# A change to a kernel

A Trainium2 kernel in raw Bass. Each change is traced through the code before it is run; then its result is given, and at the end why.

## The inputs

From the reference program:

~~~python
D_MODEL = 2048
BATCH = 1
SEQ = 512
DEPTH = 1
DEC_BATCH = 1
DEC_SEQ = 32
PAST_LEN = 1024
CHUNK = 64
Q_BLOCK = 128
D_MIX = D_MODEL
ATT_WIDTH = D_MIX // 2
ML_WIDTH = D_MIX - ATT_WIDTH
ATT_HEADS = 8
ATT_DV = ATT_WIDTH // ATT_HEADS
ATT_DQK = ATT_DV // 2
ML_HEADS = 8
ML_DK = ML_WIDTH // ML_HEADS
ML_DV = ML_WIDTH // ML_HEADS
CONV_W = 4
D_FF = 4 * D_MODEL
EPS = 1e-6
N_IN = 3 * ATT_WIDTH + 4 * ML_WIDTH + 2 * ML_HEADS
kernel_name = 'hymba_diffattn_mlstm_stream_step'
_drawn_inputs = setup_inputs
def setup_inputs(seed: int = 0) -> dict:
    key = jax.random.key(seed)
    ks = jax.random.split(key, 24)
    nrm = lambda kk, shape, s: s * jax.random.normal(kk, shape, jnp.float32)
    b_gates = jnp.concatenate([nrm(ks[12], (DEPTH, ML_HEADS), 0.1),
                               3.0 + nrm(ks[13], (DEPTH, ML_HEADS), 0.1)], axis=-1)
    return {
        'x_prompt': nrm(ks[0], (BATCH, SEQ, D_MODEL), 1.0),
        'x_sample': nrm(ks[1], (DEC_BATCH, DEC_SEQ, D_MODEL), 1.0),
        'cache_k': nrm(ks[2], (DEPTH, DEC_BATCH, PAST_LEN, ATT_HEADS, 2 * ATT_DQK), 1.0),
        'cache_v': nrm(ks[3], (DEPTH, DEC_BATCH, PAST_LEN, ATT_HEADS, ATT_DV), 1.0),
        'state_C': nrm(ks[4], (DEPTH, DEC_BATCH, ML_HEADS, ML_DK, ML_DV), 0.1),
        'state_n': nrm(ks[5], (DEPTH, DEC_BATCH, ML_HEADS, ML_DK), 0.1),
        'state_m': nrm(ks[6], (DEPTH, DEC_BATCH, ML_HEADS), 0.5),
        'state_conv': nrm(ks[7], (DEPTH, DEC_BATCH, CONV_W - 1, 2 * ML_WIDTH), 1.0),
        'norm1_w': 1.0 + nrm(ks[8], (DEPTH, D_MODEL), 0.02),
        'w_in': nrm(ks[9], (DEPTH, D_MODEL, N_IN), D_MODEL ** -0.5),
        'conv_w': nrm(ks[10], (DEPTH, CONV_W, 2 * ML_WIDTH), CONV_W ** -0.5),
        'conv_b': nrm(ks[11], (DEPTH, 2 * ML_WIDTH), 0.02),
        'b_gates': b_gates,
        'q_norm_w': 1.0 + nrm(ks[14], (DEPTH, ATT_DQK), 0.02),
        'k_norm_w': 1.0 + nrm(ks[15], (DEPTH, ATT_DQK), 0.02),
        'lambda_qk': nrm(ks[16], (DEPTH, 4, ATT_DQK), 0.1),
        'att_norm_w': 1.0 + nrm(ks[17], (DEPTH, ATT_DV), 0.02),
        'ml_norm_w': 1.0 + nrm(ks[18], (DEPTH, ML_DV), 0.02),
        'w_out': nrm(ks[19], (DEPTH, D_MIX, D_MODEL), D_MIX ** -0.5),
        'norm2_w': 1.0 + nrm(ks[20], (DEPTH, D_MODEL), 0.02),
        'w_up': nrm(ks[21], (DEPTH, D_MODEL, D_FF), D_MODEL ** -0.5),
        'w_down': nrm(ks[22], (DEPTH, D_FF, D_MODEL), D_FF ** -0.5),
    }
def setup_inputs(seed=0):
    import zlib
    import numpy as np
    out = dict(_drawn_inputs(seed))
    spreads = {}
    factors = {'q_norm_w': 5.559,
     'k_norm_w': 3.015,
     'att_norm_w': 5.625,
     'ml_norm_w': 8.0,
     'norm2_w': 3.427}
    for name, (base, spread) in spreads.items():
        noise = np.random.default_rng([zlib.crc32(name.encode()), seed]).standard_normal(out[name].shape)
        drawn = base * np.exp(spread * noise) if base else spread * noise
        out[name] = __import__('jax').numpy.asarray(drawn.astype(out[name].dtype))
    for name, factor in factors.items():
        out[name] = (out[name] * factor).astype(out[name].dtype)
    return out
~~~

## The kernel

This version passes the check below. Parts that the changes do not touch are left out, as marked.

~~~python
from contextlib import ExitStack
import concourse.bass as bass
from concourse import mybir
D_MODEL, SEQ, DEC, PAST = 2048, 512, 32, 1024
HEADS, DK, DQK = 8, 128, 64
D_FF = 4 * D_MODEL
CONV_W = 4
EPS = 1e-6
LAM_INIT = 0.2
P = 128
T = SEQ + DEC
HB = T // 2
# ... lines 13 to 43 left out
AW = 1280
# ... lines 45 to 47 left out
BIG = 1e30
# ... lines 49 to 82 left out
def build(nc, xT, wstream, smalls, kcT, vc, c0, yT, k_out, v_out, st_out, m_out, conv_out):
    f32, f32r, bf16 = mybir.dt.float32, mybir.dt.float32r, mybir.dt.bfloat16
    ALU, ACT, AX = mybir.AluOpType, mybir.ActivationFunctionType, mybir.AxisListType
    ctx = ExitStack()
    with ctx:
        def sb(name, shape, dt=f32):
            return ctx.enter_context(nc.sbuf_tensor(name, shape, dt))
        def sem(name):
            return ctx.enter_context(nc.semaphore(name))
        res = sb("res", [P, KT, T])
        act_hi = sb("act_hi", [P, KT, T], f32r)
        act_lo = sb("act_lo", [P, KT, T], f32r)
        w_raw = sb("w_raw", [P, 4, QW])
        w_hi = sb("w_hi", [P, 4, QW], f32r)
        w_lo = sb("w_lo", [P, 4, QW], f32r)
        sm = sb("sm", [P, S_ALL])
        ident = sb("ident", [P, P])
        ones_r = sb("ones_r", [P, P], f32r)
        ones = ones_r[:].bitcast(f32)
        rstd = sb("rstd", [P, T])
        with nc.sbuf_tensor("sq_lo", [P, 2, T], f32r) as sq_lo:
            pass
        tmp = [sb(f"tmp{i}", [P, T]) for i in range(4)]
        acc = tmp[3]
        eps_col = sb("eps_col", [P, 1])
        psum = ctx.enter_context(nc.psum_tensor("psum", [P, 8, 512], f32))
        def group(slot):
            return psum[:, 2 * slot:2 * slot + 2, 0:HB]
        def out_slot(g):
            return (U_OUT + g) % 2 if g < KT else (2, 3, 1, 0)[g % 4]
        pp = psum[:, 4:8, :]
        rows_dram = nc.dram_tensor("gate_rows", [3, HEADS, T], f32, kind="Internal").ap()
        raw_loaded = [sem(f"raw_loaded{i}") for i in range(4)]
        hi_ready, lo_ready = sem("hi_ready"), sem("lo_ready")
        quarter_done = sem("quarter_done")
        out_taken = sem("out_taken")
        smalls_loaded, consts_ready = sem("smalls_loaded"), sem("consts_ready")
        x_loaded = [sem(f"x_loaded{i}") for i in range(8)]
        x_hi, x_sq, x_lo, x_acc = sem("x_hi"), sem("x_sq"), sem("x_lo"), sem("x_acc")
        norm_done, rstd_ready, acc_clear = sem("norm_done"), sem("rstd_ready"), sem("acc_clear")
        stored = sem("stored")
        def flat(ap):
            return ap.rearrange("p a b -> p (a b)")
        def two(ap):
            return ap.rearrange("p (a b) -> p a b", a=2)
        phase_a = ExitStack()
        with phase_a:
            def sa(name, shape, dt=f32):
                return phase_a.enter_context(nc.sbuf_tensor(name, shape, dt))
            k_raw, q_raw, v_T = sa("k_raw", [P, T]), sa("q_raw", [P, T]), sa("v_T", [P, T])
            mk_u, mq_u = sa("mk_u", [P, UW]), sa("mq_u", [P, UW])
            mv_T, mo_T = sa("mv_T", [P, T]), sa("mo_T", [P, T])
            k_T = sa("k_T", [P, T])
            k_split = sa("k_split", [P, 2, SEQ], f32r)
            q_s = sa("q_s", [P, 2 * DEC])
            mk_T, mq_T = sa("mk_T", [P, CW]), sa("mq_T", [P, CW])
            v_tok, kw_tok = sa("v_tok", [P, NCH + 1, DK]), sa("kw_tok", [P, NCH + 1, DK])
            v_aug = sa("v_aug", [P, NCH + 1, DK + 1])
            with nc.sbuf_tensor("big_r", [P, 3, AW], f32r) as big_r:
                pass
            big = sa("big", [P, 3, AW])
# ... lines 144 to 150 stand in the diff
            decay = sa("decay", [P, T])
            wi_row, en_row = sa("wi_row", [P, T]), sa("en_row", [P, T])
            squares = (tmp[0], tmp[1], decay, wi_row)
            state = sa("state", [P, NCH + 1, DK + 1])
            c0_sb = sa("c0_sb", [P, DK + 1])
            den, den_hi, den_lo = big[:, 0, 0:T], big_r[:, 2, 0:T], big_r[:, 0, 0:T]
            kc_sb, vc_sb = sa("kc_sb", [P, PAST + DEC]), sa("vc_sb", [P, PAST // P, DK])
            att_T = mk_T[:, 0:T]
            s_out = big[0:64, 1, PAST + DEC:PAST + DEC + DK]
            neg_max, sums, inv = sa("neg_max", [P, 2, NCH]), sa("sums", [P, 2, NCH]), sa("inv", [P, 2, NCH])
            s_max, s_sum, s_inv = sa("s_max", [64, 1]), sa("s_sum", [64, 1]), sa("s_inv", [64, 1])
# ... lines 162 to 168 stand in the diff
                                                sa("neg_lam", [P, 1]), sa("lam_sel", [64, 1]))
            lam_p = kw_tok[:, 0, :].rearrange("p (a d) -> p a d", a=2)
            m_end, nm_end = sa("m_end", [HEADS, 2]), sa("nm_end", [HEADS, NCH + 1])
            gates = [flat(big[:, :, :])[0:GR, i * T:(i + 1) * T] for i in range(7)]
            zero_row = tmp[2][0:HEADS, :]
            gate_taken, gates_raw, gates_lf, gates_scan = sem("gate_taken"), sem("gates_raw"), sem("gates_lf"), sem("gates_scan")
            gates_exp, cols_done, cols_ready = sem("gates_exp"), sem("cols_done"), sem("cols_ready")
            rows_stored, rows_loaded, cache_loaded, c0_loaded = (sem("rows_stored"), sem("rows_loaded"),
# ... lines 177 to 183 stand in the diff
            tok_done, tok_act, decay_sum, decay_ready = (sem("tok_done"), sem("tok_act"),
                                                                  sem("decay_sum"), sem("decay_ready"))
            scores_done, max_ready, probs_ready, weights_ready = (sem("scores_done"), sem("max_ready"),
                                                                  sem("probs_ready"), sem("weights_ready"))
            at_done, at_ready, pt_ready, pv_done = sem("at_done"), sem("at_ready"), sem("pt_ready"), sem("pv_done")
            att_ready, state_ready, s_scores_done, s_max_ready = (sem("att_ready"), sem("state_ready"),
                                                                  sem("s_scores_done"), sem("s_max_ready"))
            den_abs, den_ready = sem("den_abs"), sem("den_ready")
            den_hi_ready, den_lo_ready = sem("den_hi_ready"), sem("den_lo_ready")
            s_exp_ready, s_probs_ready, h_done, h_ready, h_sq = (sem("s_exp_ready"), sem("s_probs_ready"), sem("h_done"),
                                                                 sem("h_ready"), sem("h_sq"))
            s_pt_done, s_pt_ready, s_pv_done, s_out_ready, ml_rstd, o_exp = (
                sem("s_pt_done"), sem("s_pt_ready"), sem("s_pv_done"), sem("s_out_ready"), sem("ml_rstd"), sem("o_exp"))
            silu_den, silu_sig, o_den, o_sig = sem("silu_den"), sem("silu_sig"), sem("o_den"), sem("o_sig")
            comb_done, s_att_ready, att_sq, att_ms_done, att_rstd = (sem("comb_done"), sem("s_att_ready"), sem("att_sq"),
                                                                     sem("att_ms_done"), sem("att_rstd"))
            mix_ready, mix_hi, mix_lo, x_reloaded = sem("mix_ready"), sem("mix_hi"), sem("mix_lo"), [sem(f"x_reloaded{t}") for t in range(KT)]
            dve_self, act_self, post_self, post_dve = sem("dve_self"), sem("act_self"), sem("post_self"), sem("post_dve")
            up_relu, up_hi, up_sq, up_lo, down_taken = sem("up_relu"), sem("up_hi"), sem("up_sq"), sem("up_lo"), sem("down_taken")
            def head_steps(eng, prologue, both):
                prologue(Step(0))
                both(Step(1), Step(0))
                with eng.Fori(0, HEADS // 2 - 1) as i:
                    both(Step(2, 2, i), Step(1, 2, i))
                    both(Step(3, 2, i), Step(2, 2, i))
            def ffn_steps(eng, step):
                with eng.Fori(0, NBLK // 2 - 1) as i:
                    step(Step(0, 2, i))
                    step(Step(1, 2, i))
                step(Step(NBLK - 2))
            phase_a.close()
            hid_hi = sb("hid_hi", [P, 2, BLOCK, T], f32r)
            hid_lo = sb("hid_lo", [P, 2, BLOCK, T], f32r)
            block = ctx.enter_context(nc.Block())
            @block.sync
            def _(sp):
                for q in range(4):
                    sp.dma_start(w_raw[:, q, :], wstream[q]).then_inc(raw_loaded[q], 16)
                    for i in (2, 3, 4, 5, 6, 7)[2 * q:2 * q + 2]:
                        sp.dma_start(res[:, 2 * i:2 * i + 2, :], xT[:, 2 * i:2 * i + 2, :]).then_inc(x_loaded[i], 16)
                with sp.Fori(0, QUARTERS // 4 - 1) as i:
                    for q in range(4):
                        sp.wait_ge(lo_ready, i * 4 + (q + 1))
                        sp.dma_start(w_raw[:, q, :],
                                     wstream[bass.ds(i * 4 + (q + 4), 1)].rearrange("a p n -> p (a n)")
                                     ).then_inc(raw_loaded[q], 16)
            @block.gpsimd
            def _(pool):
                n = [0]
                def const(ins):
                    n[0] += 1
                    ins.then_inc(consts_ready, 1)
                    pool.wait_ge(consts_ready, n[0])
                const(nc.gpsimd.memset(ones, 1.0))
                const(nc.gpsimd.memset(ident[:], 0.0))
                const(nc.gpsimd.memset(blk_r[:].bitcast(f32), 1.0))
                const(nc.gpsimd.memset(comb[:], 0.0))
                const(nc.gpsimd.memset(causal[:], 0.0))
                const(nc.gpsimd.memset(early_q[:], 0.0))
                const(nc.gpsimd.memset(late_row[:], 0.0))
                const(nc.gpsimd.memset(q_s[:], 0.0))
                const(nc.gpsimd.memset(mk_u[:, 0:PAD], 0.0))
                const(nc.gpsimd.memset(mq_u[:, 0:PAD], 0.0))
                const(nc.gpsimd.memset(v_aug[:, :, DK:DK + 1], 1.0))
                const(nc.gpsimd.memset(acc[:], 0.0))
                const(nc.gpsimd.memset(zero_row, 0.0))
                const(nc.gpsimd.memset(lam_sel[0:32, :], 1.0))
                const(nc.gpsimd.memset(eps_col[:], EPS))
                const(nc.gpsimd.affine_select(out=ident[:], in_=ident[:], compare_op=ALU.not_equal, fill=1.0,
                                              base=0, pattern=[[-1, P]], channel_multiplier=1))
                const(nc.gpsimd.memset(blk_r[0:64, 64:128].bitcast(f32), 0.0))
                const(nc.gpsimd.memset(blk_r[64:128, 0:64].bitcast(f32), 0.0))
                const(nc.gpsimd.affine_select(out=causal[:], in_=causal[:], compare_op=ALU.is_ge, fill=BIG,
# ... lines 257 to 264 stand in the diff
                def dma_after_waits(dst, src, done):
                    pool.wait_ge(smalls_loaded, 16)
                    pool.dma_start(dst, src).then_inc(done, 16)
                def load_head(p, first):
                    if not first:
                        pool.wait_ge(s_scores_done, p.v)
                    dma_after_waits(kc_sb[:, 0:PAST], kcT[bass.ds(p.v, 1)].rearrange("a p n -> p (a n)"), cache_loaded)
                    if not first:
                        pool.wait_ge(smalls_loaded, 16)
                        pool.wait_ge(s_pv_done, p.v)
                        pool.wait_ge(h_done, p.v)
                        pool.wait_ge(h_ready, p.v)
                    pool.dma_start(vc_sb[:], vc[bass.ds(p.v, 1)].rearrange("a p t n -> p (a t) n")).then_inc(cache_loaded, 16)
                    pool.dma_start(c0_sb[:], c0[bass.ds(p.v, 1)].rearrange("a p n -> p (a n)")).then_inc(c0_loaded, 16)
                    for r, row in enumerate((decay, wi_row, en_row)):
                        pool.dma_start(row[:], rows_dram[r, bass.ds(p.v, 1), :].to_broadcast([P, T])).then_inc(rows_loaded, 16)
# ... lines 281 to 286 stand in the diff
                                    state[:, NCH - 1:NCH + 1, :], st_stored)
                def prologue(h):
                    pool.wait_ge(gates_exp, 1)
                    pool.dma_start(rows_dram[0], gates[4][0:HEADS, :]).then_inc(rows_stored, 16)
                    pool.dma_start(rows_dram[1], gates[6][0:HEADS, :]).then_inc(rows_stored, 16)
                    pool.dma_start(rows_dram[2], tmp[0][0:HEADS, :]).then_inc(rows_stored, 16)
                    pool.dma_start(m_out, m_end[:]).then_inc(stored, 16)
                    pool.wait_ge(rows_stored, 48)
                    load_head(Step(0), True)
                def both(h, p):
                    store_head(p)
                    load_head(h, False)
                def reload(n_):
                    pool.wait_ge(mix_lo, n_ + 1)
                    pool.dma_start(res[:, SPLIT[n_], :], xT[:, SPLIT[n_], :]).then_inc(x_reloaded[SPLIT[n_]], 16)
                head_steps(pool, prologue, both)
                for n_ in range(EARLY):
                    reload(n_)
                store_head(Step(HEADS - 1))
                for n_ in range(EARLY, KT):
                    reload(n_)
                for j in range(KT):
                    if j == 0:
                        pool.wait_ge(acc_clear, 1)
                    pool.wait_ge(x_sq, KT + j + 1)
                    nc.gpsimd.tensor_tensor(acc[:], acc[:], tmp[j % 3][:], ALU.add).then_inc(x_acc, 1)
                    pool.wait_ge(x_acc, KT + j + 1)
                pool.dma_start(conv_out, conv_sb[:]).then_inc(stored, 16)
                def square(t, slot):
                    pool.wait_ge(up_relu, (t + 1).v)
                    if not (t.reg is None and t.first < 2):
                        pool.wait_ge(up_lo, (t + (-1)).v)
                    nc.gpsimd.tensor_tensor(tmp[2 + slot][:], tmp[slot][:], tmp[slot][:], ALU.mult).then_inc(up_sq, 1)
                for t in range(BLOCK):
                    square(Step(t), t % 2)
                def step(b):
                    for t in range(BLOCK):
                        square((b + 1) * BLOCK + t, t % 2)
                ffn_steps(pool, step)
                pool.wait_ge(kv_stored, 16 * 2 * HEADS)
                pool.wait_ge(st_stored, 16 * HEADS)
                for m in range(KT):
                    pool.wait_ge(down_taken, (NBLK - 1) * KT + m + 1)
                    pool.dma_start(yT[:, m, :], res[:, m, :]).then_inc(stored, 16)
                pool.wait_ge(stored, 16 * (KT + 2))
            @block.tensor
            def _(pe):
                def passes(out, w_slot, col, m, x_hi_t, x_lo_t, start, stop):
                    for n_, (w, x) in enumerate(((w_hi, x_hi_t), (w_hi, x_lo_t), (w_lo, x_hi_t))):
                        for half in range(2):
                            last = nc.tensor.matmul(out[0:m, half, :], w[:, w_slot, col:col + m],
                                                    x[:, half * HB:(half + 1) * HB],
                                                    start=start and n_ == 0, stop=stop and n_ == 2)
                    return last
                def unit(u, m=P, x_ready=None, pieces=(None, None), taken=True, slot=None):
                    out = group(u.mod(2) if slot is None else slot)
                    if taken:
                        pe.wait_ge(out_taken, (u + (-1)).v)
                    for q in range(4):
                        pe.wait_ge(lo_ready, (u * 4 + (q + 1)).v)
                        for k in range(4):
                            t = 4 * q + k
                            if x_ready is not None:
                                pe.wait_ge(x_ready, t + 1)
                            last = passes(out, q, k * P, m, act_hi[:, t, :], act_lo[:, t, :], t == 0, t == KT - 1)
                        last.then_inc(quarter_done, 1)
                        if q == 1 and pieces[0]:
                            pieces[0]()
                        if q == 3 and pieces[1]:
                            pieces[1]()
                def sum_rows(w, parts, bank):
                    for half in range(2):
                        for n_, src in enumerate(parts):
                            last = nc.tensor.matmul(pp[:, bank + half, 0:HB], w, src[:, half * HB:(half + 1) * HB],
                                                    start=n_ == 0, stop=n_ == len(parts) - 1)
                    return last
                def post(p):
                    def ms_qk():
                        pe.wait_ge(qk_sq_lo, (p + 1).v)
                        sum_rows(blk_r[:], (k_sq_hi, sq_lo[:, 0, :]), 0)
                        sum_rows(blk_r[:], (q_sq_hi, sq_lo[:, 1, :]), 2).then_inc(qk_ms_done, 1)
                    def to_tokens():
                        pe.wait_ge(silu_ready, (p + 1).v)
                        pe.wait_ge(qk_rstd, (p + 1).v)
                        for n_, (src, at0) in enumerate(((v_T, SEQ), (mk_T, CS), (mv_T, SEQ))):
                            for c in range(NCH):
                                nc.tensor.transpose(pp[:, n_, c * P:(c + 1) * P], src[:, c * P:(c + 1) * P], ident[:])
                            last = nc.tensor.transpose(pp[0:DEC, 3, n_ * P:(n_ + 1) * P], src[:, at0:at0 + DEC], ident[:])
                        last.then_inc(tok_done, 1)
# ... lines 376 to 392 stand in the diff
                            last.then_inc(scores_done, 1)
                        return piece
                    def transpose_weights():
                        pe.wait_ge(probs_ready, (p * 2 + 2).v)
                        for c in range(NCH):
                            nc.tensor.matmul(pp[:, 3, c * P:(c + 1) * P], mk_T[:, c * P:(c + 1) * P],
                                             mq_T[:, c * P:(c + 1) * P], start=True, stop=True)
                        nc.tensor.matmul(pp[0:DEC, 2, SAMPLE_KQ - P:SAMPLE_KQ], mk_T[:, CS:CW], mq_T[:, CW - P:CW],
                                         start=True, stop=True)
                        pe.wait_ge(weights_ready, (p + 1).v)
                        for j in range(NCH):
                            for i in range(j, NCH):
                                o = ATO[j] + (i - j) * P
                                last = nc.tensor.transpose(pp[:, o // 512, o % 512:o % 512 + P],
                                                           prob[0][:, OFF[i] + j * P:OFF[i] + (j + 1) * P], ident[:])
                        last.then_inc(at_done, 1)
                    def values():
                        pe.wait_ge(at_ready, (p + 1).v)
                        pe.wait_ge(pt_ready, (p + 1).v)
                        for j in range(NCH):
                            nc.tensor.matmul(pp[:, 0, j * P:SEQ], v_tok[:, j, :], at[:, ATO[j]:ATO[j] + SEQ - j * P],
                                             start=(j == 0), stop=(j == NCH - 1))
                        for c in range(NCH):
                            o = c * (DK + 1) if c < 3 else 512
                            nc.tensor.matmul(pp[:, 1 + o // 512, o % 512:o % 512 + DK + 1], kw_tok[:, c, :], v_aug[:, c, :],
                                             start=True, stop=True)
                        nc.tensor.matmul(pp[:, 2, DK + 1:2 * (DK + 1)], kw_tok[0:DEC, NCH, :], v_aug[0:DEC, NCH, :],
                                         start=True, stop=True).then_inc(pv_done, 1)
                    def sample_scores():
                        pe.wait_ge(att_ready, (p + 1).v)
                        pe.wait_ge(state_ready, (p + 1).v)
                        pe.wait_ge(cache_loaded, ((p + 1) * 32).v)
                        for b in range(3):
                            last = nc.tensor.matmul(pp[0:64, b, 0:SB], q_s[:], kc_sb[:, b * SB:(b + 1) * SB],
                                                    start=True, stop=True)
                        last.then_inc(s_scores_done, 1)
                    def mlstm():
                        pe.wait_ge(s_exp_ready, (p + 1).v)
                        for c in range(NCH):
                            o = pp[:, 0, c * P:(c + 1) * P]
                            if c:
                                nc.tensor.matmul(o, state[:, c - 1, 0:DK], mq_T[:, c * P:(c + 1) * P], start=True, stop=False)
                            nc.tensor.matmul(o, v_aug[:, c, 0:DK], decay[:, c * P:(c + 1) * P], start=(c == 0), stop=True)
                        o = pp[:, 1, 0:P]
                        nc.tensor.matmul(o, c0_sb[:, 0:DK], mq_T[:, CW - P:CW], start=True, stop=False)
                        nc.tensor.matmul(o, v_aug[0:DEC, NCH, 0:DK], decay[0:DEC, T - P:T], start=False, stop=True)
                        pe.wait_ge(den_lo_ready, (p + 1).v)
                        sum_rows(ones_r[:], (den_hi, den_lo), 2).then_inc(h_done, 1)
                    def sample_transpose():
                        pe.wait_ge(consts_ready, N_CONSTS)
                        pe.wait_ge(s_probs_ready, (p + 1).v)
                        pe.wait_ge(den_abs, (p + 1).v)
                        for j in range(PAST // P):
                            nc.tensor.transpose(pp[:, 2, j * 64:(j + 1) * 64], s_prob[:, j * P:(j + 1) * P], ident[0:64, 0:64])
                        nc.tensor.transpose(pp[0:DEC, 3, 0:64], s_prob[:, PAST:PAST + DEC], ident[0:64, 0:64]).then_inc(s_pt_done, 1)
                    def sample_values():
                        pe.wait_ge(s_pt_ready, (p + 1).v)
                        pe.wait_ge(h_sq_lo, (p + 1).v)
                        for j in range(PAST // P):
                            nc.tensor.matmul(pp[0:64, 2, 0:DK], s_pt[:, j * 64:(j + 1) * 64], vc_sb[:, j, :],
# ... lines 453 to 556 left out
            def _(act):
# ... lines 558 to 620 left out
                def post(p):
# ... lines 622 to 630 left out
                    def s0():
                        if not (p.reg is None and p.first == 0):
                            act.wait_ge(mix_ready, (p * 2).v)
                        for src, whole, high in ((k_raw, tmp[0], k_sq_hi), (q_raw, tmp[1], q_sq_hi)):
# ... lines 635 to 646 left out
                    def s1():
# ... lines 648 to 653 left out
                        for m in range(2):
                            h = slice(64 * m, 64 * m + 64)
                            nc.scalar.activation(q_hi[h, m, :], q_raw[h, 0:SEQ], ACT.Copy)
                            last = nc.scalar.activation(k_split[h, m, :], k_T[h, 0:SEQ], ACT.Copy)
                        last.then_inc(qk_hi, 1)
# ... lines 659 to 823 left out
            def _(dve):
# ... lines 825 to 829 left out
                def split(q):
# ... lines 831 to 834 left out
                    nc.vector.tensor_tensor(w_lo[:, slot, :], w_raw[:, slot, :], w_hi[:, slot, :].bitcast(f32),
                                            ALU.subtract).then_inc(lo_ready, 1)
                def x_tile(k):
                    dve.wait_ge(x_hi, k + 1)
                    nc.vector.scalar_tensor_tensor(out=act_lo[:, k, :], in0=res[:, k, :], scalar=sm[:, S_N1 + k:S_N1 + k + 1],
                                                   in1=act_hi[:, k, :].bitcast(f32), op0=ALU.mult, op1=ALU.subtract
# ... lines 841 to 864 left out
                link(nc.vector.scalar_tensor_tensor(out=neg_lam[:], in0=lam4[:, 3:4], scalar=-LAM_INIT, in1=lam4[:, 2:3],
                                                    op0=ALU.add, op1=ALU.subtract))
# ... lines 867 to 874 left out
                def gates_scan_stage():
                    z, b, g, M, m = (gates[i][0:HEADS, :] for i in (1, 3, 0, 4, 5))
                    dve.wait_ge(gates_lf, 1)
                    link(nc.vector.scalar_tensor_tensor(out=z, in0=z, scalar=0.0, in1=gates[2][0:HEADS, :],
                                                        op0=ALU.min, op1=ALU.subtract))
# ... lines 880 to 884 left out
                def gates_max_stage():
                    z, b, g, M, m = (gates[i][0:HEADS, :] for i in (1, 3, 0, 4, 5))
                    link(nc.vector.tensor_tensor(g, g, b, ALU.subtract))
# ... lines 888 to 896 left out
                OUTS = {K_: k_raw, Q_: q_raw, V_: v_T, MV: mv_T, MO: mo_T}
                def evac(h, n_):
# ... lines 899 to 902 left out
                    if n_ == K_ and not (h.reg is None and h.first == 0):
                        dve.wait_ge(qk_lo, h.v)
# ... lines 905 to 916 left out
                    nc.vector.tensor_tensor(dst[:, CS + PAD:UW], src[:, 1, SEQ - HB:HB], rstd[:, SEQ:T], ALU.mult).then_inc(out_taken, 1)
                def post(p):
                    k_links = [0]
                    def own(ins):
                        k_links[0] += 1
                        ins.then_inc(post_dve, 1)
                        dve.wait_ge(post_dve, (p * DVE_LINKS + k_links[0]).v)
                    def conv(u, out, tile):
                        wcol = sm[:, S_CW:S_CB].rearrange("p (c j) -> p c j", j=CONV_W)
                        for j in range(CONV_W):
                            w = wcol[:, bass.ds((p + tile).v, 1), j:j + 1].rearrange("p a j -> p (a j)")
                            if j == 0:
                                own(nc.vector.tensor_scalar(out[:], u[:, 0:CW], w, sm[:, bass.ds((p + (tile + S_CB)).v, 1)],
                                                            ALU.mult, ALU.add))
                            else:
                                i = nc.vector.scalar_tensor_tensor(out=out[:], in0=u[:, j:j + CW], scalar=w, in1=out[:],
                                                                   op0=ALU.mult, op1=ALU.add)
                                if j < CONV_W - 1:
                                    own(i)
                                else:
                                    i.then_inc(conv_ready, 1)
                        c = bass.ds((p + tile).v, 1)
                        nc.vector.tensor_copy(conv_sb[:, c, 0, :].rearrange("p a j -> p (a j)"), u[:, SEQ:CS])
                        nc.vector.tensor_copy(conv_sb[:, c, 1, :].rearrange("p a j -> p (a j)"), u[:, UW - PAD:UW])
                    def s0():
                        dve.wait_ge(out_taken, (p * PER_HEAD + (U_HEAD + PER_HEAD)).v)
                        conv(mk_u, mk_T, HEADS)
                        conv(mq_u, mq_T, 0)
                        dve.wait_ge(sq_ready, (p + 1).v)
                        square_lo(0, k_sq_hi)
                        square_lo(1, q_sq_hi).then_inc(qk_sq_lo, 1)
                    def square_lo(i, high):
                        return nc.vector.tensor_tensor(sq_lo[:, i, :], tmp[i][:], high.bitcast(f32), ALU.subtract)
                    def silu_one(e, n_):
                        dve.wait_ge(conv_exp, (p * 2 + n_).v)
                        nc.vector.tensor_scalar(e[:], e[:], 1.0, LN_MAX, ALU.add, ALU.min).then_inc(silu_den, 1)
                    def silu(e, out, scale, n_):
                        dve.wait_ge(silu_sig, (p * 2 + n_).v)
                        nc.vector.scalar_tensor_tensor(out=out[:, 0:SEQ], in0=out[:, 0:SEQ], scalar=scale, in1=e[:, 0:SEQ],
                                                       op0=ALU.mult, op1=ALU.mult)
                        return nc.vector.scalar_tensor_tensor(out=out[:, CS:CW], in0=out[:, CS:CW], scalar=scale,
                                                              in1=e[:, SEQ:T], op0=ALU.mult, op1=ALU.mult)
                    def s0b():
                        silu_one(tmp[2], 1)
                        silu_one(tmp[3], 2)
                        silu(tmp[2], mk_T, DK ** -0.5, 1)
                        silu(tmp[3], mq_T, 1.0, 2).then_inc(silu_ready, 1)
                    def s1():
                        dve.wait_ge(qk_rstd, (p + 1).v)
                        nc.vector.scalar_tensor_tensor(out=k_T[:], in0=k_raw[:], scalar=sm[:, S_KN:S_KN + 1], in1=tmp[0][:],
                                                       op0=ALU.mult, op1=ALU.mult)
                        nc.vector.scalar_tensor_tensor(out=kc_sb[:, PAST:], in0=k_raw[:, SEQ:T], scalar=sm[:, S_KN:S_KN + 1],
                                                       in1=tmp[0][:, SEQ:T], op0=ALU.mult, op1=ALU.mult)
                        nc.vector.scalar_tensor_tensor(out=q_raw[:], in0=q_raw[:], scalar=qn8[:], in1=tmp[1][:],
                                                       op0=ALU.mult, op1=ALU.mult).then_inc(qk_ready, 1)
                        dve.wait_ge(qk_ready, (p + 1).v)
                        nc.vector.tensor_copy(q_s[0:64, 0:DEC], q_raw[0:64, SEQ:T])
                        own(nc.vector.tensor_copy(q_s[64:128, DEC:2 * DEC], q_raw[64:128, SEQ:T]))
                        decay_exponents()
                        dve.wait_ge(qk_hi, (p + 1).v)
# ... lines 977 to 983 stand in the diff
                    def decay_exponents():
                        dve.wait_ge(rows_loaded, ((p + 1) * 48).v)
                        for c in range(NCH):
                            nc.vector.tensor_tensor(decay[:, c * P:(c + 1) * P], decay[:, c * P:(c + 1) * P], causal[:], ALU.add)
                        nc.vector.tensor_tensor(decay[:, SEQ:T], decay[:, SEQ:T], causal[:, 0:DEC], ALU.add).then_inc(decay_sum, 1)
                    def maxima(m):
                        dve.wait_ge(scores_done, (p * 2 + (m + 1)).v)
                        for i in range(NCH):
                            last = nc.vector.tensor_reduce(neg_max[:, m, i:i + 1], pp[:, i, 0:(i + 1) * P], axis=AX.X,
                                                           op=ALU.max, negate=True)
                        last.then_inc(max_ready, 1)
                    def s3():
                        maxima(0)
                    def s4():
                        maxima(1)
                        dve.wait_ge(probs_ready, (p * 2 + 1).v)
                        own(nc.vector.reciprocal(inv[:, 0, :], sums[:, 0, :]))
                        for i in range(NCH):
                            s = slice(OFF[i], OFF[i] + (i + 1) * P)
                            last = nc.vector.tensor_scalar(prob[0][:, s], prob[0][:, s], inv[:, 0, i:i + 1], None, ALU.mult)
                        own(last)
                        dve.wait_ge(probs_ready, (p * 2 + 2).v)
                        own(nc.vector.reciprocal(inv[:, 1, :], sums[:, 1, :]))
                        own(nc.vector.tensor_scalar(inv[:, 1, :], inv[:, 1, :], neg_lam[:], None, ALU.mult))
                        for i in range(NCH):
                            s = slice(OFF[i], OFF[i] + (i + 1) * P)
                            last = nc.vector.scalar_tensor_tensor(out=prob[0][:, s], in0=prob[1][:, s], scalar=inv[:, 1, i:i + 1],
                                                                  in1=prob[0][:, s], op0=ALU.mult, op1=ALU.add)
                        last.then_inc(weights_ready, 1)
                    def s5():
                        dve.wait_ge(at_done, (p + 1).v)
                        dve.wait_ge(decay_ready, (p + 1).v)
                        nc.vector.tensor_copy(at[:, 1024:AW], pp[:, 2, 0:256])
                        nc.vector.tensor_tensor(decay[:, 0:SEQ], pp[:, 3, :], decay[:, 0:SEQ], ALU.mult)
                        nc.vector.tensor_tensor(decay[0:DEC, SEQ:T], pp[0:DEC, 2, SAMPLE_KQ - DEC:SAMPLE_KQ], decay[0:DEC, SEQ:T],
                                                ALU.mult).then_inc(pt_ready, 1)
                    def s6():
                        dve.wait_ge(pv_done, (p + 1).v)
                        dve.wait_ge(c0_loaded, ((p + 1) * 16).v)
                        if not (p.reg is None and p.first == 0):
                            dve.wait_ge(st_stored, (p * 16).v)
                        own(nc.vector.tensor_copy(state[:, 0, :], pp[:, 1, 0:DK + 1]))
                        for c in range(1, NCH):
                            src = pp[:, 1, c * (DK + 1):(c + 1) * (DK + 1)] if c < 3 else pp[:, 2, 0:DK + 1]
                            own(nc.vector.scalar_tensor_tensor(out=state[:, c, :], in0=state[:, c - 1, :],
                                                               scalar=wi_row[:, (c + 1) * P - 1:(c + 1) * P], in1=src,
                                                               op0=ALU.mult, op1=ALU.add))
                        nc.vector.scalar_tensor_tensor(out=state[:, NCH, :], in0=c0_sb[:], scalar=wi_row[:, T - 1:T],
                                                       in1=pp[:, 2, DK + 1:2 * (DK + 1)], op0=ALU.mult, op1=ALU.add)
                        nc.vector.tensor_tensor(mq_T[:, P:SEQ], mq_T[:, P:SEQ], wi_row[:, P:SEQ], ALU.mult)
                        nc.vector.tensor_tensor(mq_T[:, CS:CW], mq_T[:, CS:CW], wi_row[:, SEQ:T], ALU.mult).then_inc(state_ready, 1)
                        dve.wait_ge(state_ready, (p + 1).v)
                        own(nc.vector.tensor_scalar(den[:, SEQ:T], mq_T[:, CS:CW], c0_sb[:, DK:DK + 1], None, ALU.mult))
                        nc.vector.tensor_tensor(den[0:DEC, SEQ:T], den[0:DEC, SEQ:T], decay[0:DEC, SEQ:T], ALU.add)
                        nc.vector.tensor_copy(den[:, 0:P], decay[:, 0:P])
                        for c in range(1, NCH):
                            s = slice(c * P, (c + 1) * P)
                            last = nc.vector.scalar_tensor_tensor(out=den[:, s], in0=mq_T[:, s], scalar=state[:, c - 1, DK:DK + 1],
                                                                  in1=decay[:, s], op0=ALU.mult, op1=ALU.add)
                        last.then_inc(den_ready, 1)
                    def s7():
                        dve.wait_ge(den_hi_ready, (p + 1).v)
                        nc.vector.tensor_tensor(den_lo, den, den_hi.bitcast(f32), ALU.subtract).then_inc(den_lo_ready, 1)
# ... lines 1047 to 1105 left out
                def split_mix(n_):
                    t = SPLIT[n_]
                    dve.wait_ge(mix_hi, n_ + 1)
                    nc.vector.tensor_tensor(act_lo[:, t, :], res[:, t, :], act_hi[:, t, :].bitcast(f32),
                                            ALU.subtract).then_inc(mix_lo, 1)
                def mlp_in(j):
                    t = MLP_TILES[j]
                    dve.wait_ge(x_hi, KT + j + 1)
                    nc.vector.scalar_tensor_tensor(out=act_lo[:, t, :], in0=res[:, t, :], scalar=sm[:, S_N2 + t:S_N2 + t + 1],
                                                   in1=act_hi[:, t, :].bitcast(f32), op0=ALU.mult, op1=ALU.subtract
# ... lines 1116 to 1157 left out
                def hidden_lo(t, k, parity):
                    dve.wait_ge(up_hi, (t + 1).v)
                    dve.wait_ge(up_sq, (t + 1).v)
                    nc.vector.tensor_tensor(hid_lo[:, parity, k, :], tmp[2 + k % 2][:], hid_hi[:, parity, k, :].bitcast(f32),
                                            ALU.subtract).then_inc(up_lo, 1)
# ... lines 1163 to 1195 left out
def kernel(x_prompt, x_sample, cache_k, cache_v, state_C, state_n, state_m, state_conv,
# ... lines 1197 to 1262 left out
    def side(s):
        t = slice(0, SEQ) if s == 0 else slice(SEQ, T)
# ... lines 1265 to 1267 left out
~~~

## The check

Each version is built for the chip and then run in the instruction-level simulator with its race detector on. The run must end, and the outputs must be finite and agree with the reference within bounds. A version can fail by a data race, a semaphore race, a deadlock, NaN or inf, wrong values, a read of memory that it has not written, or a refusal by the build. The simulator fills memory that was never written with NaN and refuses most reads of bytes that still belong to an earlier tile.

## Change 1, to the kernel above

~~~diff
--- before.py
+++ after.py
@@ -144,7 +144,8 @@
             prob = [big[:, 0, :], big[:, 1, :]]
             at = big[:, 2, :]
             q_hi = big_r[:, 2, 0:2 * SEQ].rearrange("p (m t) -> p m t", m=2)
-            q_lo = big_r[:, 1, 0:SEQ]
+            q_lo = big_r[:, 1, 0:2 * SEQ].rearrange("p (m t) -> p m t", m=2)
+            q_lo_zero = big[:, 1, 0:2 * SEQ].rearrange("p (m t) -> p m t", m=2)
             k_sq_hi, q_sq_hi, sq_hi = (big_r[:, i, 0:T] for i in (1, 2, 0))
             s_prob = big[0:64, 1, 0:PAST + DEC]
             s_pt = big[:, 2, 0:9 * 64]
@@ -162,7 +163,7 @@
             blk_r = sa("blk_r", [P, P], f32r)
             comb = sa("comb", [64, DEC])
             causal = sa("causal", [P, P])
-            late_row, early_q = sa("late_row", [1, P], bf16), sa("early_q", [1, P], bf16)
+            late_row, early_q = sa("late_row", [P, P], bf16), sa("early_q", [P, P], bf16)
             g_col, ws_col = sa("g_col", [P, NCH + 1, HEADS]), sa("ws_col", [P, NCH + 1, HEADS])
             conv_sb = sa("conv_sb", [P, 2 * HEADS, 2, PAD])
             qn8, an8, lam4, neg_lam, lam_sel = (sa("qn8", [P, 1]), sa("an8", [P, 1]), sa("lam4", [P, 4]),
@@ -177,7 +178,7 @@
                                                                  sem("cache_loaded"), sem("c0_loaded"))
             lam_sum, lam_exp = sem("lam_sum"), sem("lam_exp")
             kv_stored, st_stored = sem("kv_stored"), sem("st_stored")
-            qk_hi, qk_lo = sem("qk_hi"), sem("qk_lo")
+            qk_hi, qk_lo, q_lo_cleared = sem("qk_hi"), sem("qk_lo"), sem("q_lo_cleared")
             qk_sq_lo, h_sq_lo, att_sq_lo = sem("qk_sq_lo"), sem("h_sq_lo"), sem("att_sq_lo")
             sq_ready, conv_ready, conv_exp = sem("sq_ready"), sem("conv_ready"), sem("conv_exp")
             qk_ms_done, qk_rstd, qk_ready, silu_ready = sem("qk_ms_done"), sem("qk_rstd"), sem("qk_ready"), sem("silu_ready")
@@ -257,8 +258,8 @@
                                               base=0, pattern=[[1, P]], channel_multiplier=-1))
                 const(nc.gpsimd.affine_select(out=comb[:], in_=comb[:], compare_op=ALU.not_equal, fill=1.0,
                                               base=0, pattern=[[-1, DEC]], channel_multiplier=1))
-                const(nc.gpsimd.memset(early_q[:, 0:64], 1.0))
-                const(nc.gpsimd.memset(late_row[:, 64:128], -BIG))
+                const(nc.gpsimd.memset(early_q[0:1, 0:64], 1.0))
+                const(nc.gpsimd.memset(late_row[0:1, 64:128], -BIG))
                 const(nc.gpsimd.affine_select(out=comb[:], in_=comb[:], compare_op=ALU.not_equal, fill=1.0,
                                               base=-DEC, pattern=[[-1, DEC]], channel_multiplier=1))
                 assert n[0] == N_CONSTS, n
@@ -281,6 +282,8 @@
                 def store_head(p):
                     pool.wait_ge(qk_ready, (p + 1).v)
                     dma_after_waits(k_out[bass.ds(p.v, 1)].rearrange("a p n -> p (a n)"), k_T[:], kv_stored)
+                    nc.gpsimd.memset(q_lo_zero[64:128, 0, :], 0.0)
+                    nc.gpsimd.memset(q_lo_zero[0:64, 1, :], 0.0).then_inc(q_lo_cleared, 1)
                     pool.dma_start(v_out[bass.ds(p.v, 1)].rearrange("a p n -> p (a n)"), v_T[:]).then_inc(kv_stored, 16)
                     pool.wait_ge(state_ready, (p + 1).v)
                     dma_after_waits(st_out[bass.ds(p.v, 1)].rearrange("a s p n -> p (a s) n"),
@@ -376,17 +379,17 @@
                     def scores(m):
                         def piece():
                             if m == 0:
+                                pe.wait_ge(q_lo_cleared, (p + 1).v)
                                 pe.wait_ge(qk_lo, (p + 1).v)
                                 pe.wait_ge(tok_act, (p + 1).v)
                             else:
                                 pe.wait_ge(probs_ready, (p * 2 + 1).v)
                             for i in range(NCH):
                                 w = (i + 1) * P
-                                h = slice(64 * m, 64 * m + 64)
                                 n = max(w, 2 * P)
                                 nc.tensor.matmul(pp[:, i, 0:n], q_hi[:, m, i * P:(i + 1) * P], k_split[:, m, 0:n],
                                                  start=True, stop=False, skip_group_check=True)
-                                nc.tensor.matmul(pp[:, i, 0:n], q_lo[h, i * P:(i + 1) * P], k_split[h, m, 0:n],
+                                nc.tensor.matmul(pp[:, i, 0:n], q_lo[:, m, i * P:(i + 1) * P], k_split[:, m, 0:n],
                                                  start=False, stop=False, skip_group_check=True)
                                 last = nc.tensor.matmul(pp[:, i, w - P:w], early_q[:], late_row[:],
                                                         start=False, stop=True, skip_group_check=True)
@@ -977,7 +980,7 @@
                         for m in range(2):
                             h, other = slice(64 * m, 64 * m + 64), slice(64 - 64 * m, 128 - 64 * m)
                             nc.vector.tensor_copy(q_hi[other, m, :], q_hi[h, m, :].bitcast(f32))
-                            nc.vector.tensor_tensor(q_lo[h, :], q_raw[h, 0:SEQ], q_hi[h, m, :].bitcast(f32), ALU.subtract)
+                            nc.vector.tensor_tensor(q_lo[h, m, :], q_raw[h, 0:SEQ], q_hi[h, m, :].bitcast(f32), ALU.subtract)
                             last = nc.vector.tensor_tensor(k_split[other, m, :], k_T[h, 0:SEQ], k_split[h, m, :].bitcast(f32),
                                                            ALU.subtract)
                         last.then_inc(qk_lo, 1)
~~~

### Trace

1. The diff, hunk by hunk.
- `q_lo` grows from [128, 512] to a [128, 2, 512] view of row 1 of `big_r`; `q_lo_zero` is its f32 view through `big`.
- `late_row` and `early_q` go from [1, 128] to [128, 128] bf16.
- A semaphore `q_lo_cleared` is added.
- Two constant memsets are confined to partition 0.
- `store_head` gains two Pool memsets and one increment.
- `scores` gains a wait and loses `h`; its second matmul now contracts 128 partitions.
- DVE writes `q_lo[h, m, :]`.

2. Space and addresses. `q_lo` occupies columns 0 to 1023 of a 1280-column row, so it stays inside. The `with ... as big_r: pass` followed by `big` of the same [128, 3, 1280] 4-byte shape puts both names on the same bytes, and the `prob`, `den` and `den_hi` views already rest on that. The SBUF page in the Trainium skill counts bytes per partition, so a [1, 128] bf16 tensor and a [128, 128] one both cost 256 bytes per partition when reserved. No growth arises. One semaphore joins roughly 125 against the 256 on the core, of which some are reserved.

3. Are all of `early_q` and `late_row` written before the matmul reads 128 partitions? `memset(early_q[:], 0.0)` and `memset(late_row[:], 0.0)` now cover every partition. `early_q[0:1, 0:64]` becomes 1 and `late_row[0:1, 64:128]` becomes -1e30 later. Each `const` waits for its own increment, so the overwrite follows the zero. The call count stays equal to `N_CONSTS`. The product is 1 × -1e30 from partition 0 plus 127 zero products: the same mask, applied to rows 0 to 63 and columns 64 to 127 of the diagonal block. Closed.

4. Is `q_lo` fully written? For m = 0, DVE writes partitions 0:64 of columns 0:512 and Pool writes 64:128. For m = 1, DVE writes 64:128 of columns 512:1024 and Pool writes 0:64. The four rectangles tile the region and do not overlap, so DVE and Pool need no order between themselves. Zero through the f32 name is the same bits as f32r zero, and `blk_r` is initialised in that way. Both memsets are SBUF writes starting at partition 64 or 0, with 64 partitions, which Pool can make.

5. Values. `q_hi[:, m]` holds q_hi in both halves; `k_split[:, m]` holds k_hi in `h` and k_lo in `other`. The first matmul gives q_hi·k_hi + q_hi·k_lo. The second gives q_lo·k_hi + 0·k_lo. All k_lo values are finite and written before `qk_lo`. The sum equals the old one.

6. Does PE wait for all writers? `pe.wait_ge(q_lo_cleared, (p + 1).v)` needs 1 at head 0, 5 at head 4, 8 at head 7. `store_head` increments once a head, on the second memset only. Does that cover the first? The two memsets use Q7 cores 4-7 and 0-3. The GPSIMD page in the Trainium skill warns that consecutive Pool instructions are no barrier between cores, while an instruction's completion joins all eight cores and idle ones still answer. The PSUM page calls the GpSimd queue strict FIFO. A core that owes work to the first memset reaches its answer to the second after its share of the first. That supports the second increment standing for both, with a little residue over whether landing is covered for an idle core.

7. Can the memset hit live bytes of row 1? `k_sq_hi` is row 1, columns 0:544, in use from `s0`. Pool first passes `pool.wait_ge(qk_ready, (p + 1).v)`. DVE raises that after `qk_rstd`, which is downstream of `sum_rows(blk_r[:], (k_sq_hi, ...))` by the names `qk_ms_done` and `qk_rstd`; ACT's lines for it are left out. DVE's own `square_lo` read precedes in its queue and is waited for by PE through `qk_sq_lo`. So the square's readers are finished.

8. The former head's `prob[1]` and `s_prob` cover the same columns. ACT's `s0` begins with `act.wait_ge(mix_ready, (p * 2).v)`, and `qk_ready` of head p lies after it, so p = 1 waits for both mix results of head 0. `s_out` starts at column 1056 and is untouched. Gate rows in flat columns 1280 to 2303 (part of gate 2, gate 3 and part of 4) are read before head 0: Pool itself waits `rows_stored` 48 after copying gate 4. Some readers of the others stand in left-out lines, but `prob[1]` and `k_sq_hi` writes already follow them in the chain.

9. After scores, does ACT overwrite row 1 too early? `prob[1]` for m = 1 follows the second `scores_done`. During m = 0 the exponentials go to row 0. Columns 512:1024 of row 1 stay intact until `scores(1)` has read them. The next memset waits for the next `qk_ready`. Race closed.

10. Deadlock: does Pool reach the memset before PE needs it? Head 0: `prologue` loads head 0, then `both` calls `store_head(0)`, whose `qk_ready` ≥ 1 precedes scores. A middle head, 4: before `store_head(4)` Pool runs `load_head(4)`, which waits `s_scores_done`, `s_pv_done`, `h_done` and `h_ready` ≥ 4, all events of heads 0 to 3. None needs scores of head 4. The increment comes before `state_ready`, which does depend on scores, so that order is right.

11. Head 7 differs: `for n_ in range(EARLY): reload(n_)` precedes `store_head(Step(HEADS - 1))`. Each `reload` waits `mix_lo` ≥ n_ + 1, raised by DVE's `split_mix(n_)`. Should DVE place any early split after a step of head 7 that needs its scores, PE would wait for `q_lo_cleared` 8, Pool for `mix_lo`, DVE for PE. The calls of `split_mix` and the value of `EARLY` are left out. The name and position suggest splits of earlier heads' tiles ahead of head 7's store, but they do not show whether those precede `s3`. No printed line makes the cycle; none excludes it.

12. Weighing. Values, coverage and reuse of row 1 close. The riskiest new access is the Pool memset into row 1, closed by `pool.wait_ge(qk_ready, (p + 1).v)` and the new PE wait. The one open place is the last head's order on Pool, a possible hang that rests on unseen lines. The forecast is a pass, with deadlock as the main alternative.

Verdict before the run: it passes the check (chance of passing: 66 in 100).

### Result

The version read memory that it had not written, or went out of bounds.

~~~text
RuntimeError: Attempt to read data for sbuf tensor big_r (id: 37) accessed memory that's potentially conflicting with
  - big (line 131, 
~~~

## Trying a fix

The message says that a read through `big_r` (id 37) met bytes that conflict with `big`; `line 131` belongs to `big`, and the rest is cut. The two names share bytes, and the simulator refuses most reads under one name of bytes last written under the other. The added `q_lo_zero` is a view of `big`: Pool clears [64:128, 0] and [0:64, 1] through it. DVE then fills only the complementary rectangles through `big_r`. In `scores(0)` the new matmul reads all 128 partitions of `q_lo[:, m, ...]`, half of them last written as `big`. The repair must put the zeros there under `big_r`. The `blk_r` memsets show the form: `.bitcast(f32)` on the f32r tensor. Both clears have the slip; `early_q` and `late_row` have one name each.

~~~diff
--- before.py
+++ after.py
@@ -146,5 +146,4 @@
             q_hi = big_r[:, 2, 0:2 * SEQ].rearrange("p (m t) -> p m t", m=2)
             q_lo = big_r[:, 1, 0:2 * SEQ].rearrange("p (m t) -> p m t", m=2)
-            q_lo_zero = big[:, 1, 0:2 * SEQ].rearrange("p (m t) -> p m t", m=2)
             k_sq_hi, q_sq_hi, sq_hi = (big_r[:, i, 0:T] for i in (1, 2, 0))
             s_prob = big[0:64, 1, 0:PAST + DEC]
@@ -283,6 +282,6 @@
                     pool.wait_ge(qk_ready, (p + 1).v)
                     dma_after_waits(k_out[bass.ds(p.v, 1)].rearrange("a p n -> p (a n)"), k_T[:], kv_stored)
-                    nc.gpsimd.memset(q_lo_zero[64:128, 0, :], 0.0)
-                    nc.gpsimd.memset(q_lo_zero[0:64, 1, :], 0.0).then_inc(q_lo_cleared, 1)
+                    nc.gpsimd.memset(q_lo[64:128, 0, :].bitcast(f32), 0.0)
+                    nc.gpsimd.memset(q_lo[0:64, 1, :].bitcast(f32), 0.0).then_inc(q_lo_cleared, 1)
                     pool.dma_start(v_out[bass.ds(p.v, 1)].rearrange("a p n -> p (a n)"), v_T[:]).then_inc(kv_stored, 16)
                     pool.wait_ge(state_ready, (p + 1).v)
~~~

All four rectangles of `q_lo` are now written under `big_r`, the name that PE reads, with the same addresses, zeros and semaphore counts. No space is added, and later `prob[1]` writes go over those bytes before they are read as `big`. The refusal stopped the first run early, so the last head's order on Pool remains untested: `reload` precedes the clear there. A deadlock or a race report is the residual risk; a pass is likelier. Chance of passing: 75 in 100.

The patched version passed the check.

The run confirms that the clears under `big_r` satisfy the check; the patched version was not run on a chip. The patch changes no address, value or order, so it only quiets the check, and it gives up nothing of the change. The try names the `scores(0)` matmul as the reader, which the message does not do. That `prob[1]` is rewritten before it is read rests partly on left-out lines.

## Why change 1 failed

The rule is the check's own: it "refuses most reads of bytes that still belong to an earlier tile", and the message shows that ownership goes by tensor name. Before the change PE read only `q_lo[h, ...]`, the half that DVE had written through `big_r`. On a chip only addresses count, and zero has the same bits in f32 and f32r, so this fault is the checker's objection alone; the failing version was not run on a chip.

The trace in hindsight. Step 4 went wrong. It tiled the four rectangles correctly, then said "Zero through the f32 name is the same bits as f32r zero, and `blk_r` is initialised in that way". The second half is false: `memset(blk_r[:].bitcast(f32), 1.0)` changes the dtype and keeps the tensor, while `q_lo_zero` changes the tensor. Step 2 had noted the two names on one set of bytes, but excused it by `prob`, `den` and `den_hi` without asking whether any of those is read under the other name. The printed lines show the habit: `den_lo` is written through `big_r` and read through it, `den` through `big`, and `q_hi[h, m, :].bitcast(f32)` stays on `big_r`.

Step 6 reasons from Q7 cores 4-7 and 0-3. Cores are counted from the operand's start partition, so both 64-partition memsets begin at core 0 and use the same four cores; its idle-core residue falls away. Step 11's possible deadlock did not occur: the patched version keeps that order and passed. Step 12 inherits the error of step 4: it calls coverage closed and the last head's order the one open place.

To carry over. Where two tensors share bytes, check for each new write that every reader uses the same tensor name, not merely the same address; a `bitcast` keeps the name, a view of the other tensor does not.
